# A change to a kernel

A Trainium2 kernel in raw Bass. Each change is traced through the code before it is run; then its result is given, and at the end why.

## The inputs

From the reference program:

~~~python
D_MODEL = 1024
BATCH = 1
SEQ = 128
DEPTH = 2
DEC_BATCH = 1
DEC_SEQ = 512
PAST_LEN = 128
GRID_W = 64
HY_W = 256
HY_ORDER = 2
N_BANDS = 8
POS_EMB = 1 + 2 * N_BANDS
FILT_HID = 64
N_HEADS = 8
Q_LORA = 256
KV_LORA = 128
NOPE_DIM = 64
ROPE_DIM = 32
V_DIM = 64
ROPE_BASE = 10000.0
Q_BLOCK = 128
FN_GROUPS = 4
FN_GROUP_W = 64
FN_W = FN_GROUPS * FN_GROUP_W
N_BRANCH = 3
D_FF = 2816
EPS = 1e-6
IN_COLS = 3 * HY_W + Q_LORA + KV_LORA + ROPE_DIM + FN_W + N_BRANCH * D_MODEL
kernel_name = 'hybrid_hyena_mla_fnet_diffusion_step'
_drawn_inputs = setup_inputs
def setup_inputs(seed: int = 0) -> dict:
    key = jax.random.key(seed)
    ks = jax.random.split(key, 32)
    f32 = jnp.float32
    def nrm(k, shape, scale=1.0):
        return jax.random.normal(k, shape, f32) * scale
    D = D_MODEL
    return {
        'x_prompt': nrm(ks[0], (BATCH, SEQ, D)),
        'x_sample': nrm(ks[1], (DEC_BATCH, DEC_SEQ, D)),
        'cache_ckv': nrm(ks[2], (DEC_BATCH, DEPTH, PAST_LEN, KV_LORA)),
        'cache_krope': nrm(ks[3], (DEC_BATCH, DEPTH, PAST_LEN, ROPE_DIM)),
        'c': nrm(ks[4], (DEC_BATCH, D)),
        'c_ctx': nrm(ks[5], (D,)),
        'w_ada': nrm(ks[6], (DEPTH, D, 9 * D), 0.5 * D ** -0.5),
        'b_ada': nrm(ks[7], (DEPTH, 9 * D), 0.01),
        'norm_g': 1.0 + nrm(ks[8], (DEPTH, 3, D), 0.05),
        'w_ffn_up': nrm(ks[9], (DEPTH, 2, D, 2 * D_FF), D ** -0.5),
        'w_ffn_down': nrm(ks[10], (DEPTH, 2, D_FF, D), D_FF ** -0.5),
        'w_in': nrm(ks[11], (DEPTH, D, IN_COLS), D ** -0.5),
        'hy_conv_w': nrm(ks[12], (DEPTH, 3, 3 * HY_W), 3 ** -0.5),
        'hy_conv_b': nrm(ks[13], (DEPTH, 3 * HY_W), 0.01),
        'hy_filt_w1': nrm(ks[14], (DEPTH, POS_EMB, FILT_HID), POS_EMB ** -0.5),
        'hy_filt_b1': nrm(ks[15], (DEPTH, FILT_HID), 0.1),
        'hy_filt_w2': nrm(ks[16], (DEPTH, FILT_HID, FILT_HID), FILT_HID ** -0.5),
        'hy_filt_b2': nrm(ks[17], (DEPTH, FILT_HID), 0.1),
        'hy_filt_w3': nrm(ks[18], (DEPTH, FILT_HID, 2 * HY_ORDER * HY_W), FILT_HID ** -0.5),
        'hy_skip': nrm(ks[19], (DEPTH, HY_ORDER, HY_W), 0.5),
        'w_hy_out': nrm(ks[20], (DEPTH, HY_W, D), HY_W ** -0.5),
        'q_norm_g': 1.0 + nrm(ks[21], (DEPTH, Q_LORA), 0.05),
        'w_qb': nrm(ks[22], (DEPTH, Q_LORA, N_HEADS * (NOPE_DIM + ROPE_DIM)), Q_LORA ** -0.5),
        'kv_norm_g': 1.0 + nrm(ks[23], (DEPTH, KV_LORA), 0.05),
        'w_kvb': nrm(ks[24], (DEPTH, KV_LORA, N_HEADS * (NOPE_DIM + V_DIM)), KV_LORA ** -0.5),
        'w_mla_o': nrm(ks[25], (DEPTH, N_HEADS * V_DIM, D), (N_HEADS * V_DIM) ** -0.5),
        'w_fnet': nrm(ks[26], (DEPTH, FN_W, D), FN_W ** -0.5),
        'w_out': nrm(ks[27], (DEPTH, D, D), D ** -0.5),
        'final_g': 1.0 + nrm(ks[28], (D,), 0.05),
    }
def setup_inputs(seed=0):
    import zlib
    import numpy as np
    out = dict(_drawn_inputs(seed))
    spreads = {}
    factors = {'cache_ckv': 8.0,
     'cache_krope': 8.0,
     'b_ada': 3.813,
     'hy_conv_b': 23.735,
     'hy_filt_b1': 6.957,
     'hy_filt_b2': 5.897,
     'q_norm_g': 8.0}
    for name, (base, spread) in spreads.items():
        noise = np.random.default_rng([zlib.crc32(name.encode()), seed]).standard_normal(out[name].shape)
        drawn = base * np.exp(spread * noise) if base else spread * noise
        out[name] = __import__('jax').numpy.asarray(drawn.astype(out[name].dtype))
    for name, factor in factors.items():
        out[name] = (out[name] * factor).astype(out[name].dtype)
    return out
~~~

## The kernel

This version passes the check below. Parts that the changes do not touch are left out, as marked.

~~~python
import math
from contextlib import ExitStack
from itertools import accumulate
import numpy as np
import concourse.bass as bass
import concourse.mybir as mybir
F32 = mybir.dt.float32
F32R = mybir.dt.float32r
ALU = mybir.AluOpType
ACT = mybir.ActivationFunctionType
AX = mybir.AxisListType
P = 128
D = 1024
KT = D // P
TL, TC = 512, 128
T = TL + TC
TH = T // 2
DEPTH = 2
# ... lines 19 to 24 left out
QK = NOPE + ROPE
# ... lines 26 to 29 left out
FAST_CHUNKS = [4, 6, 6, 6]
# ... lines 31 to 41 left out
ADA_TILES = 72
# ... lines 43 to 50 left out
HALVES = [[(0, TH, 0)], [(TH, TL, 0), (TL, T, 1)]]
# ... lines 52 to 108 left out
def before(places):
    last, out = {}, []
# ... lines 111 to 161 left out
    _, at, q = PRODUCT_AT[g]
    return at[q, name]
ADA_EARLY = 16
ADA_DOTS = 12
ADA_PLAN = {(0, 0): [0, 0, 2, 2, 2, 2, 1, 1] + [2] * 4 + [2] * 8 + [2] * 4 + [2] * 6 + [1, 1, 0, 0],
# ... lines 167 to 170 left out
ADA_LATE = ADA_EARLY + sum(ADA_PLAN[0, 0])
# ... lines 172 to 235 left out
def first_order():
    orders = [(l, o) for l in range(DEPTH) for o in range(2)]
    ada = [("ada",)]
# ... lines 239 to 257 left out
class Due:
    def __init__(self, start=()):
        self.n = dict(start)
    def __call__(self, sem, k=1):
        self.n[sem.name] = self.n.get(sem.name, 0) + k
        return self.n[sem.name]
    def now(self, sem):
        return self(sem, 0)
def program(nc, x, w_ada, w_up, w_down, w_mix, w_qkv, w_gate, w_proj, w_out, tables, small, cst_in, cvec, feats, par,
            w_first, fpar_in, c_cols, y_out, ckv_out, krope_out):
    ctx = ExitStack()
    with ctx:
        def sem(name):
            return ctx.enter_context(nc.semaphore(name))
# ... lines 272 to 280 left out
        (wlo,), _ = place(base + 4 * KT * T, ("wlo", [P, SLOTS, PANEL], F32R))
        SM0 = at
        (smh, sml, cs_t, pr, ada, gm), at = place(
            at, ("small_hi", [P, NSM], F32R), ("small_lo", [P, NSM], F32R), ("constants", [P, NCST], F32),
            ("params", [P, NPAR], F32), ("ada_t", [P, DEPTH * ADA_TILES, 2], F32), ("norm_scale", [P, 24, 2], F32))
# ... lines 286 to 295 left out
        (sg, hf, acc, sq, tn, cb, adaw), end1 = place(
            W0, ("gate_act", [P, 2, T], F32), ("hidden", [P, 2, T], F32), ("sq_sum", [P, T], F32),
            ("squares", [P, T], F32), ("scaled", [P, 2, T], F32), ("c_rows", [P, 2, D], F32), ("w_ada", [P, 2, D], F32))
        ADAW = end1 - 4 * 2 * D
        (ab2,), _ = place(ADAW, ("start_abs_taps2", [P, 5, HYW], F32))
        (w3b, fpar), _ = place(ADAW, ("start_w3", [P, 4 * HYW], F32), ("filter_params", [P, NFP], F32))
        (early, pieces), _ = place(N0, ("w_ada_early", [P, 4, D], F32), ("w_ada_rows", [P, KT, 4 * P], F32))
        (ab1, hid21), _ = place(N0 + 4 * 8 * D, ("start_abs_taps1", [P, 5, HYW], F32), ("start_filter_hidden1", [P, T], F32))
        (tb0, sd0, smraw), _ = place(
            X0, ("start_tables", [P, 2, 4, 2 * P], F32), ("start_taps", [P, 2, 5, 2 * HYW], F32), ("small_raw", [P, NSM], F32))
        (fqp,), _ = place(X0 + 4 * (16 * P + 20 * HYW + NSM), ("freq_pairs", [P, 2, 2, 2 * HYW], F32))
        (mz0, mz20, mk0, mr0), _ = place(
            W0, ("start_sin_h", [P, T], F32), ("start_sin_z", [P, T], F32), ("start_sin_k", [P, T], F32), ("start_sin_r", [P, T], F32))
        (asd0,), _ = place(N0 + 4 * 4 * D + 4 * 4 * P, ("start_taps_abs", [P, 5, 2 * HYW], F32))
        ada_rows = pieces[0:2, 0, :]
        (sq1, fqo), _ = place(W0, ("squares1", [P, T], F32), ("freq_out", [P, 2, 2 * HYW], F32))
        (hid20, ab0), _ = place(base + 4 * KT * T + 4 * (2 * SLOTS - 1) * PANEL,
                                ("start_filter_hidden", [P, T], F32), ("start_abs_taps0", [P, 5, HYW], F32))
        (ft0,), _ = place(base + 4 * KT * T + 4 * (2 * SLOTS - 1) * PANEL + 4 * T, ("start_features", [P, T], F32))
        (qa, kvr, krr), A0 = place(W0, ("q_low", [P, 2, T], F32), ("kv_low", [P, T], F32), ("k_rope_h2", [P, T], F32))
        (qnh, qnl), _ = place(W0, ("qn_hi", [P, 2, T], F32R), ("qn_lo", [P, 2, T], F32R))
# ... lines 317 to 323 left out
        (fnh,), _ = place(X0, ("fnet_in_hi", [P, 2, T], F32R))
        (fah,), _ = place(X0 + 2 * XT, ("fnet_mid_hi", [P, 5, 512], F32R))
        (fal,), _ = place(XL + 2 * XT, ("fnet_mid_lo", [P, 5, 512], F32R))
        (fnl,), _ = place(XL, ("fnet_in_lo", [P, 2, T], F32R))
        (fq,), _ = place(base + 4 * 10 * HYW, ("filter_freq", [P, 5, 2 * HYW], F32))
        (uh, ul, art), _ = place(base, ("u_hi", [P, 5, HYW], F32R), ("u_lo", [P, 5, HYW], F32R), ("att_scaled", [P, 3, T], F32))
        (more,), _ = place(W0 + 4 * 4 * T, ("raw_more", [P, (RAW_RING - 4 * SLOTS) * BLK], F32))
        (wlo_more,), _ = place(W0 + 4 * 4 * T, ("wlo_more", [P, (RAW_RING - 4 * SLOTS) * BLK], F32R))
        nraw, _ = place(N0 + 4 * KT * T, ("n_sum_raw", [P, KT, T], F32))
# ... lines 333 to 337 left out
        sum_tmp, _ = place(SM0, ("n_sum_tmp", [P, 4, TH], F32))
        (yh,), _ = place(X0 + 2 * XT, ("spec_hi", [P, 10, HYW], F32R))
        (yl,), _ = place(XL + 2 * XT, ("spec_lo", [P, 10, HYW], F32R))
        (asq_q,), _ = place(X0 + 6 * XT, ("att_sq_q", [P, 2, T], F32))
        (asq_kv,), _ = place(XL + 6 * XT, ("att_sq_kv", [P, T], F32))
        (krt0,), _ = place(XL, ("k_rope_tmp", [P, TL], F32))
        (pth, ptl), _ = place(base, ("probs_t_hi", [P, 5, TL], F32R), ("probs_t_lo", [P, 5, TL], F32R))
        (vh, vl, krt), _ = place(SM0, ("v_hi", [P, KEYS], F32R), ("v_lo", [P, KEYS], F32R), ("q_rope_tmp", [P, TL], F32))
# ... lines 346 to 348 left out
        (qh,), _ = place(X0 + 6 * XT, ("q_hi", [P, 2, T], F32R))
        (ql,), _ = place(XL + 6 * XT, ("q_lo", [P, 2, T], F32R))
        gate_out, _ = place(CS0, ("gate_out0", [P, T], F32), ("gate_out1", [P, T], F32))
        (pch, pcl), _ = place(PR0 + 4000, ("ctx_probs_hi", [P, TC], F32R), ("ctx_probs_lo", [P, TC], F32R))
        khs, kls = (kh, kh1), (kl, kl1)
        assert max(end1, end3, end4) <= nc.sbuf_usable_end
        (gb, yc, prod), _ = place(W0, ("gates", [P, 3, 3, T], F32), ("mixed", [P, 2, T], F32), ("branch", [P, T], F32))
        tps = ctx.enter_context(nc.psum_tensor("tile_psum", [P, 2, 2, 512], F32))
# ... lines 357 to 389 left out
        def smat(ap, at, n=P):
            return ap[:, at:at + n]
        loaded, low_loaded = [sem(f"panel_loaded{s}") for s in range(SLOTS)], [sem(f"panel_low_loaded{s}") for s in range(SLOTS)]
        hi_ready, lo_ready = sem("panel_hi_ready"), sem("panel_lo_ready")
# ... lines 394 to 399 stand in the diff
        tile_free = [sem(f"tile_free{s}") for s in range(2)]
        misc_done = [sem(f"misc_done{s}") for s in range(2)]
        misc_free = [sem(f"misc_free{s}") for s in range(2)]
        dve_own = sem("dve_own")
        consts_in, small_in, par_in, fpar_arrived = sem("constants_in"), sem("small_in"), [sem(f"params_in{l}") for l in range(DEPTH)], sem("filter_params_in")
# ... lines 405 to 452 left out
        def releases(places, but=()):
            last = {}
# ... lines 455 to 477 left out
            def tile(self):
                s, self.tiles = self.tiles % 2, self.tiles + 1
                return Slot(s, tile_done[s], tile_free[s], self.due)
# ... lines 481 to 485 left out
        def _(pe):
# ... lines 487 to 516 left out
            def tile():
                return taken(slots.tile()).s
# ... lines 519 to 525 left out
            def all_read(frees):
                for f in frees:
                    pe.wait_ge(f, due.now(f) + 1)
            def xs_of(hi, lo, k):
                return [(hi[:, k, j * TH:(j + 1) * TH], lo[:, k, j * TH:(j + 1) * TH]) for j in range(2)]
            def gemm(p, b0, hi, lo, k0, n, each=None, low=False):
                t = taken(slots.tile())
                for k in range(n):
                    if each is not None:
                        pe.wait_ge(*each(k))
# ... lines 536 to 553 left out
            def coming(sem, n):
                now = due.now(sem)
                due(sem, n)
                return lambda k: (sem, now + (k + 1))
            held, norms_open = {}, {}
            def pair(i, j, n, hi, lo, each=None, mid=None):
# ... lines 560 to 563 left out
                tok = slice(j * TH, (j + 1) * TH)
                for k in range(n):
                    if each is not None:
                        pe.wait_ge(*each(k))
# ... lines 568 to 593 left out
            def from_norm():
                now = due.now(n_ready)
                due(n_ready, 2 * KT)
                return lambda j: lambda k: (n_ready, now + KT * j + k + 1)
            def begin(steps, coming, opened, n, hi, lo):
                for i, j in steps[:6]:
                    late = (i, j) == (1, 0) and not opened
# ... lines 601 to 609 left out
            def ffn(opened=False):
                coming_n = from_norm()
                for c, n in enumerate(CHUNKS):
                    steps = walk(n, first=c == 0)
                    now = due.now(hid_ready)
# ... lines 615 to 624 left out
            fast, groups, sums_done_n = [0], [0], [0]
            def fast_factor(name):
                a, b_ = slice(0, TH), slice(TH, T)
                of = {"P1": (slice(0, 4), a, 0), "P2": (slice(4, 8), a, 1), "P4": (slice(4, 8), b_, 6)}
                if name in of:
                    ks, tok, b = of[name]
# ... lines 631 to 678 left out
            def fast_ffn(last_chunk=3):
                coming_n = from_norm()
                for c, n in enumerate(FAST_CHUNKS):
                    now = due.now(hid_ready)
                    steps = walk(n, first=True)
                    if c == 0:
                        due(hid_ready, 2 * n)
                        begin(steps, coming_n, False, KT, nh, nl)
                        for i, j in steps[6:]:
                            pair(i, j, KT, nh, nl)
                    else:
                        due(hid_ready, n + 1)
                    def hidden(k, j):
                        return hid_ready, now + (steps.index((k, j)) + 1 if c == 0 else k + 1 + (k == n - 1 and j == 1))
                    opened = []
                    def head():
                        p, t = panel_hi(), taken(slots.tile())
                        opened.extend([p, t])
                        held[0] = p
                        for k in range(n - 1):
                            pe.wait_ge(*hidden(k, 0))
                            for b in range(2):
                                for m in range(2):
                                    pe.matmul(tps[:, t.s, m, 0:TH], blk(p, m * n + k)[0], (xh, xl)[b][:, k, 0:TH], start=k == 0 and b == 0, stop=False)
                    def rest():
                        p, t = opened
                        panel_lo(p)
                        for k in range(n - 1):
                            for m in range(2):
                                pe.matmul(tps[:, t.s, m, 0:TH], blk(p, m * n + k)[1], xh[:, k, 0:TH], start=False, stop=False)
                        pe.wait_ge(*hidden(n - 1, 0))
                        for w, x_ in ((0, xh), (0, xl), (1, xh)):
                            for m in range(2):
                                ins = pe.matmul(tps[:, t.s, m, 0:TH], blk(p, m * n + n - 1)[w], x_[:, n - 1, 0:TH], start=False, stop=w == 1)
                        ins.then_inc(t.done, 1)
                    down = walk(4, last=c == 3)
                    if c:
                        fast_up(n, head)
                        rest()
                    for i, j in down[1 if c else 0:2 if c == 3 else 8]:
                        pair(i, j, n, xh, xl, (lambda k: hidden(k, j)) if i == 0 else None)
                    if c == 3:
                        end(down, n, xh, xl)
# ... lines 722 to 816 left out
            for l in range(DEPTH):
# ... lines 818 to 837 left out
                def to_channels_hi(part, ts, take, w_of, small_at, each=None):
                    p = kept_hi()
                    for c in range(2):
                        if part == 0:
                            ts.append((take[c][0], taken(take[c][1]())))
                        for k in range(4):
                            if each is not None and part == 0 and c == 0:
                                pe.wait_ge(*each(k))
# ... lines 846 to 849 left out
                    if each is not None and part == 0:
                        pe.wait_ge(*each(4))
# ... lines 852 to 927 left out
                def low_sums():
                    pe.wait_ge(asq_ready, due(asq_ready, 2))
                    m = taken(slots.tile())
                    for t in range(5):
                        tok = slice(t * P, (t + 1) * P)
# ... lines 933 to 944 left out
                def part_of_gate(f):
                    q, p = f // 2, panel0 + GATE_POS[f // 8]
                    out, b0, tok = tps[:, 1, q % 2, 0:TH], q // 2 % 2 * KT, slice(q % 2 * TH, (q % 2 + 1) * TH)
# ... lines 948 to 970 left out
                for what, n in HEAD_ORDER:
# ... lines 972 to 996 left out
                    elif what == "S":
                        if qt == 0:
                            if h_ % 2:
                                pe.wait_ge(keys_turned, l + 1)
                            pe.wait_ge(keys[h_].free, keys[h_].free_at)
# ... lines 1002 to 1017 left out
                    elif what == "P":
                        for t in (turned, vals):
                            pe.wait_ge(t.free, t.free_at)
# ... lines 1021 to 1046 left out
        def _(sp):
            due = Due()
            at, tiles_in = [0], [0]
            def ada_load(n):
                for _ in range(n):
# ... lines 1052 to 1055 left out
                    if t < ADA_DOTS:
                        if t >= 4:
                            sp.wait_ge(ada_used, t - 3)
                        sp.dma_start(early[:, t % 4, :], w_ada[t]).then_inc(early_in[t % 4], 16)
                    elif t < ADA_EARLY:
                        pass
                    else:
                        sp.wait_ge(ada_used, t - 1)
                        if t == ADA_EARLY:
                            sp.wait_ge(l1_ready, DEPTH * 2)
                        sp.dma_start(adaw[:, t % 2, :], w_ada[t]).then_inc(ada_in[t % 2], 16)
            def load(src):
# ... lines 1068 to 1070 left out
                if p - 8 in FAST_AT:
                    sp.wait_ge(ada_used, ADA_BY[p - 4])
                if KINDS[p] == "fast":
                    g = FAST_OF[p]
                    for half, bs in enumerate(FAST_HALVES):
                        for each in releases([RAW_BEFORE[p][b] for b in bs]):
                            sp.wait_ge(*each)
# ... lines 1078 to 1082 left out
                else:
                    for each in releases(RAW_BEFORE[p] + (HI_BEFORE[p] if KINDS[p] == "kept" else [])):
                        sp.wait_ge(*each)
# ... lines 1086 to 1139 left out
            sp.wait_ge(stored, 2 * 16 * KT + DEPTH * 16)
            sp.wait_ge(krope_stored, DEPTH * 16)
        @block.gpsimd
        def _(pool):
# ... lines 1144 to 1147 left out
            pool.dma_start(smraw[:, :], small).then_inc(small_in, 16)
            pool.dma_start(w3b[:, :], par[1][:, W3:]).then_inc(w3_in[1], 16)
            pool.dma_start(pr[:, 0:W3], par[0][:, 0:W3]).then_inc(par_in[0], 16)
            pool.wait_ge(small_hi, 1)
# ... lines 1152 to 1157 stand in the diff
                    pool.wait_ge(hi_ready, ROUNDED[p])
                    pool.dma_start(t_keep[t, 0], whi[:, s, :].bitcast(F32)).then_inc(table_kept[t], 16)
                    pool.wait_ge(lo_ready, ROUNDED[p])
                    pool.dma_start(t_keep[t, 1], wlo[:, s, :].bitcast(F32)).then_inc(table_kept[t], 16)
                if p in PROJ_AT:
# ... lines 1163 to 1180 left out
                    for m in range(2, KT):
                        if m > 2:
                            pool.wait_ge(y_used, l * KT + m - 2)
                        gates_kept(m)
                        pool.dma_start(gb[:, m % 3], g_keep[m]).then_inc(g_in[m % 3], 16)
                        if m == 3:
# ... lines 1187 to 1195 stand in the diff
            slots = Slots(due)
            at = [0]
            def round_panel():
                p = at[0]
                at[0] += 1
                if p < len(KINDS) and KINDS[p] != "kept":
                    cols = WIDTH.get(KINDS[p], PANEL)
                    act.wait_ge(loaded[p % SLOTS], ARRIVED[p])
                    for each in own_wait(p):
                        act.wait_ge(*each)
                    for b, r, h_, n in spans(p, range(len(RAW_AT[p]))):
                        w = min(cols - b * BLK, n * BLK)
                        ins = act.activation(hi_at(h_, n)[:, 0:w], raw_at(r, n)[:, 0:w], ACT.Copy)
# ... lines 1209 to 1226 left out
            def seen(slot):
                act.wait_ge(slot.done, slot.done_at)
                return slot
            def tile():
                return seen(slots.tile())
# ... lines 1232 to 1235 left out
            def square(m, t=None):
                if t is not None:
                    act.wait_ge(t.free, t.free_at)
                act.activation(sq[:, :], h[:, m, :], ACT.Square).then_inc(sq_out, 1)
            def root(out, width, m, ready):
                act.activation(halves(out), mps[:, m.s, :, 0:TH], ACT.Sqrt, bias=eps, scale=1.0 / width).then_inc(ready, 1)
            hi_made = [0]
            def token_root(j):
# ... lines 1244 to 1246 left out
                act.activation(rs[:, 3 * j:3 * j + 3], mps[:, m, 0, 0:6:2], ACT.Sqrt, bias=eps, scale=1.0 / D).then_inc(rms_out, 1)
# ... lines 1248 to 1257 left out
            def squares_of(i, j):
                t = slots.tile()
                act.wait_ge(t.free, t.free_at)
                act.wait_ge(sq_used, due.now(sq_used))
# ... lines 1262 to 1289 left out
            def ffn(norm, last):
                for c, n in enumerate(CHUNKS):
                    for i, j in walk(n, first=c == 0):
                        t = tile()
                        tok = slice(j * TH, (j + 1) * TH)
                        act.activation(sg[:, i % 2, tok], tps[:, t.s, 0, 0:TH], ACT.Silu).then_inc(sg_out, 1)
                        act.wait_ge(t.free, t.free_at)
                        act.activation(xh[:, i, tok], hf[:, i % 2, tok], ACT.Copy).then_inc(hid_hi, 1)
# ... lines 1298 to 1302 left out
                        if c == 0 and (i, j) == (1, 0):
                            norm_hi(*norm, 1, range(4, KT))
                    if c == 2:
                        into_h_last(*last)
                    else:
                        into_h()
            def split_hi(out, src, ready=op_hi):
                act.activation(out, src, ACT.Copy).then_inc(ready, 1)
            fast = [0]
            def fast_group(g, n):
                p, bs = PANEL_OF[g], FAST_GROUPS[n]
                if n == 0:
                    act.wait_ge(fast_in[0][g % SLOTS], FAST_ARRIVED[p, 0])
                else:
                    act.wait_ge(sums_made, 4 * g + {1: 1, 2: 4, 3: 3}[n])
                for each in releases([HI_BEFORE[p][b] for b in bs]):
                    act.wait_ge(*each)
                for _, r, h_, k in spans(p, bs):
                    ins = act.activation(hi_at(h_, k), raw_at(r, k), ACT.Copy)
                ins.then_inc(fast_hi, 1)
# ... lines 1323 to 1329 stand in the diff
                if g % 6 == 0:
                    act.wait_ge(ada_used, ADA_BY[PANEL_OF[g]])
                act.wait_ge(product, product_at(g, "P1"))
                act.activation(sg[:, g % 2, 0:TH], mps[:, 0, g % 2, 0:TH], ACT.Copy).then_inc(p1_kept, 1)
            def keep_p5(g):
                act.wait_ge(product, product_at(g, "P5"))
                act.activation(hf[:, g % 2, TH:T], mps[:, 1, g % 2, 0:TH], ACT.Copy).then_inc(p5_kept, 1)
            def silu21(g):
                act.wait_ge(product, product_at(g, "P4"))
                act.activation(sg[:, g % 2, TH:T], mps[:, 0, g % 2, 0:TH], ACT.Silu).then_inc(act21, 1)
            def fast_up(n):
                g0 = fast[0]
                fast[0] += n
                def hidden_hi(q, tok=slice(0, T)):
                    act.wait_ge(both_hidden, due(both_hidden))
                    act.activation(xh[:, q, tok], hf[:, (g0 + q) % 2, tok], ACT.Copy).then_inc(hid_hi, 1)
                for q in range(n):
                    g = g0 + q
                    if q + 1 < n:
                        fast_group(g + 1, 0)
                        keep_p1(g)
                        fast_group(g + 1, 1)
# ... lines 1352 to 1355 left out
                    if q + 1 < n:
                        fast_group(g + 1, 2)
# ... lines 1358 to 1361 left out
                    if q + 1 < n:
                        fast_group(g + 1, 3)
                    if q:
                        hidden_hi(q - 1)
                hidden_hi(n - 1, slice(0, TH))
                silu21(g0 + n - 1)
                hidden_hi(n - 1, slice(TH, T))
                round_panel()
# ... lines 1370 to 1376 stand in the diff
                            t = tile()
                            tok = slice(j * TH, (j + 1) * TH)
                            act.activation(sg[:, i % 2, tok], tps[:, t.s, 0, 0:TH], ACT.Silu).then_inc(sg_out, 1)
                            act.wait_ge(t.free, t.free_at)
                            act.activation(xh[:, i, tok], hf[:, i % 2, tok], ACT.Copy).then_inc(hid_hi, 1)
                            if (i, j) in turn_of(n, first=True):
                                round_panel()
                            if (i, j) == (0, 0):
                                norm_hi(*norm, 1, range(4))
                            if (i, j) == (1, 0):
                                norm_hi(*norm, 1, range(4, KT))
                            if (i, j) == (2, 1):
                                sum_to_hi(0)
                            if (i, j) == (3, 0):
                                sum_to_hi(2)
                    else:
                        fast_up(n)
                    if c == 3:
                        before_last()
# ... lines 1396 to 1410 stand in the diff
            def first_small():
                act.wait_ge(small_in, due(small_in, 16))
                split_hi(smh[:, :], smraw[:, :], small_hi)
            def first_filter(l, o, f):
                m = tile()
                if f < 4:
                    if l or o:
                        act.wait_ge(fq_kept[f], 32 * (2 * l + o))
                    act.activation(fqp[:, f, :, :], tps[:, m.s, :, :], ACT.Copy).then_inc(m.free, 1)
                    act.wait_ge(m.free, m.free_at)
# ... lines 1421 to 1425 left out
                act.activation(fqo[:, o, :], tps[:, m.s, 0, :], ACT.Copy).then_inc(m.free, 1)
                act.wait_ge(m.free, m.free_at)
# ... lines 1428 to 1463 left out
            act.activation(ada_rows[:, :], tps[0:2, t.s, 0, :], ACT.Copy).then_inc(t.free, 1)
# ... lines 1465 to 1469 left out
            first = {"taps": lambda *which: slots.misc(), "turned": slots.misc, "norms": lambda *which: slots.tile(), "filter": first_filter,
                     "sums": first_sums, "spread": lambda a, b: norm_hi(0, 0, 0, range(a, b)), "abs": first_abs, "max": nothing, "small": first_small,
                     "square": first_square, "add": nothing, "round": round_panel, "chain": lambda: sin(hid21), "signs": nothing, "ada": nothing}
# ... lines 1473 to 1476 left out
            for l in range(DEPTH):
                def before_mixer():
                    act.dma_start(pr[:, :], par[l]).then_inc(par_in[l], 16)
# ... lines 1480 to 1486 stand in the diff
                    t = tile()
                    for c in range(2):
                        split_hi(fnh[:, c, j * TH:(j + 1) * TH], tps[:, t.s, c, 0:TH])
                def hyena_in(j):
                    t = tile()
                    for c in range(2):
                        for bank, c0, c1, t0, t1, g in SEGMENTS[1:] if j else SEGMENTS[:1]:
                            ins = act.activation(upad[:, c, t0 + 1 + 2 * g:t1 + 1 + 2 * g], tps[:, t.s, c, c0:c1], ACT.Copy)
                            ins.then_inc(t.free if c and g == j else conv_in, 1)
                def q_in(j):
                    t = tile()
                    for c in range(2):
                        ins = act.activation(qa[:, c, j * TH:(j + 1) * TH], tps[:, t.s, c, 0:TH], ACT.Copy)
# ... lines 1500 to 1511 left out
                act.wait_ge(n_ready, due.now(n_ready))
# ... lines 1513 to 1533 left out
                act.activation(halves(kvr[:, :]), tile2(t), ACT.Copy).then_inc(t.free, 1)
                act.wait_ge(t.free, t.free_at)
                low_squares()
                t = tile()
                act.activation(halves(krr[FHID:P, :]), tps[FHID:P, t.s, :, 0:TH], ACT.Copy).then_inc(t.free, 1)
                round_panel()
                act.wait_ge(t.free, t.free_at)
# ... lines 1541 to 1554 left out
                def forward(o, f):
# ... lines 1556 to 1558 left out
                    if (o, f) == (1, 2):
                        act.wait_ge(fn_lo[0].free, fn_lo[0].free_at)
# ... lines 1561 to 1564 left out
                def low_sums():
                    m = tile()
                    act.activation(lrs[:, 0:5], tps[:, m.s, 0, 0:10:2], ACT.Sqrt, bias=eps, scale=1.0 / (2 * P))
                    act.activation(lrs[:, 5:10], tps[:, m.s, 0, 10:20:2], ACT.Sqrt, bias=eps, scale=1.0 / P).then_inc(m.free, 1)
# ... lines 1569 to 1604 left out
                def gate_job(q):
# ... lines 1606 to 1608 left out
                    act.activation(gate_out[q // 2 % 2][:, q % 2 * TH:(q % 2 + 1) * TH], tps[:, 1, q % 2, 0:TH], ACT.Copy).then_inc(fill_free, 1)
# ... lines 1610 to 1624 left out
                for what, n in HEAD_ORDER:
                    h_, qt = n // 5, n % 5
                    if what == "Q":
# ... lines 1628 to 1631 left out
                        act.activation(qf[Q, TL:T], mps[Q, t.s, 1, TL - TH:TH], ACT.Copy).then_inc(q_copy, 1)
# ... lines 1633 to 1640 left out
                    elif what == "QS":
                        act.wait_ge(q_roped, due(q_roped))
                        split_hi(qh[ROWS[n % 2], n % 2, :], qf[ROWS[n % 2], :])
                        if n == 1:
                            act.wait_ge(keys_cleared, l + 1)
                            act.activation(kh1[ROPE_AT[1], :], kh[ROPE_AT[0], :].bitcast(F32), ACT.Copy)
                            act.activation(kl1[ROPE_AT[1], :], kl[ROPE_AT[0], :].bitcast(F32), ACT.Copy).then_inc(keys_turned, 1)
# ... lines 1648 to 1650 left out
                    elif what == "S":
# ... lines 1652 to 1654 left out
                        act.activation(keys_of(probs(n), qt), scores(m.s, qt), ACT.Exp, bias=stat[:, 3 + c:4 + c],
                                       scale=QK ** -0.5, accum_out=stat[:, 6 + c:7 + c]).then_inc(m.free, 1)
# ... lines 1657 to 1662 left out
                    elif what == "P":
                        t = seen(slots.head_tile())
                        rows = slice((n % 2) * VD, (n % 2 + 1) * VD)
                        split_hi(xh[rows, 2 + n // 2, :], flat(tps, t.s)[rows, 0:T])
                    elif what == "F":
# ... lines 1668 to 1673 left out
                for m in range(KT):
# ... lines 1675 to 1678 left out
                    for _ in PROJECTIONS:
                        slots.tile()
                    act.wait_ge(y_done, due(y_done))
# ... lines 1682 to 1688 stand in the diff
            due = Due()
            slots = Slots(due)
            at, tiles_done, made = [0], [0], [0]
# ... lines 1692 to 1701 left out
            def split_half(b):
                p = at[0]
                at[0] += b
                if p < len(KINDS):
                    r, half = p % SLOTS, WIDTH.get(KINDS[p], PANEL) // 2
                    cols = slice(b * half, (b + 1) * half)
# ... lines 1708 to 1721 left out
            def seen(slot):
                dve.wait_ge(slot.done, slot.done_at)
                return slot
            def tile():
                return seen(slots.tile())
# ... lines 1727 to 1734 left out
            def add_square():
                dve.wait_ge(sq_out, due(sq_out))
                dve.tensor_tensor(acc[:, :], acc[:, :], sq[:, :], ALU.add).then_inc(sq_used, 1)
# ... lines 1738 to 1745 left out
            def normalise(layer, i, j, m, ks):
                def scale(k):
# ... lines 1748 to 1760 left out
                for k in ks:
# ... lines 1762 to 1765 left out
                    if k + 1 == KT:
                        dve.sem_inc(m.free, 1)
# ... lines 1768 to 1781 left out
            def ada_tiles(n):
                for _ in range(n):
# ... lines 1784 to 1794 left out
                    dve.scalar_tensor_tensor(out=junk_at[0], in0=w, scalar=1.0, in1=cb[:, 0, :], op0=ALU.mult, op1=ALU.mult,
                                             accum_out=ada[:, t, 0:1]).then_inc(ada_half, 1)
                    dve.scalar_tensor_tensor(out=w, in0=w, scalar=1.0, in1=cb[:, 1, :], op0=ALU.mult, op1=ALU.mult,
                                             accum_out=ada[:, t, 1:2]).then_inc(ada_used, 1)
            def section(layer, j):
                sec = slice(layer * ADA_TILES + 8 * j, layer * ADA_TILES + 8 * j + 8)
                b_ada = cst("b_ada")[:, sec].unsqueeze(2).broadcast_to([P, 8, 2])
                dve.wait_ge(ada_used, sec.stop)
# ... lines 1803 to 1810 left out
            def ada_step(n):
                for _ in range(n):
                    ada_tiles(1)
                    if tiles_done[0] == ADA_DOTS:
                        tiles_done[0] = ADA_EARLY
                        dve.sem_inc(ada_used, ADA_EARLY - ADA_DOTS)
# ... lines 1817 to 1819 left out
            def sum_squares(i, j):
                tok = slice(j * TH, (j + 1) * TH)
# ... lines 1822 to 1829 left out
                if i == 3:
                    dve.sem_inc(sum_ready, 1)
            def update(section, i, j):
                t = tile()
                for m in range(2):
                    for a, b, g in HALVES[j]:
                        hs = h[:, 2 * i + m, a:b]
                        ins = dve.scalar_tensor_tensor(out=hs, in0=tps[:, t.s, m, a - j * TH:b - j * TH],
                                                       scalar=ada[:, l * ADA_TILES + 8 * section + 2 * i + m, g:g + 1],
                                                       in1=hs, op0=ALU.mult, op1=ALU.add)
                ins.then_inc(t.free, 1)
                dve.wait_ge(t.free, t.free_at)
# ... lines 1842 to 1880 left out
            def ffn(f, norm, m1, last):
                plan = ADA_PLAN[0, 0]
                for c, n in enumerate(CHUNKS):
                    for i, j in walk(n, first=c == 0):
                        t = tile()
                        tok = slice(j * TH, (j + 1) * TH)
                        dve.wait_ge(sg_out, due(sg_out))
                        dve.tensor_tensor(hf[:, i % 2, tok], sg[:, i % 2, tok], tps[:, t.s, 1, 0:TH], ALU.mult).then_inc(t.free, 1)
                        dve.wait_ge(t.free, t.free_at)
# ... lines 1890 to 1902 left out
                    plan = plan[n + 4:]
                return m1
            fast = [0]
            def weight_sum(g, out, a, b):
# ... lines 1907 to 1911 left out
                if n != 2:
                    for each in releases([RAW_BEFORE[p][out]]):
                        dve.wait_ge(*each)
# ... lines 1915 to 1926 left out
            def fast_sum11(g):
# ... lines 1928 to 1930 left out
                dve.tensor_tensor(y, y, tps[:, slots.tiles % 2, g % 2, 0:TH], ALU.add).then_inc(sum11, 1)
            def fast_sum22(g):
# ... lines 1933 to 1935 left out
                dve.tensor_tensor(y, y, mps[:, 0, g % 2, 0:TH], ALU.add).then_inc(sum22, 1)
            def fast_sum12(g):
# ... lines 1938 to 1940 left out
                dve.tensor_tensor(y, y, mps[:, 1, g % 2, 0:TH], ALU.add).then_inc(sum12, 1)
            def fast_up(n, plan):
                g0 = fast[0]
                fast[0] += n
                def hidden(q, tok=slice(0, T)):
# ... lines 1946 to 1948 left out
                    dve.wait_ge(*((act11, g + 1) if tok.stop == TH else (act21, g + 1)))
                    y = hf[:, g % 2, tok]
                    dve.tensor_tensor(y, sg[:, g % 2, tok], y, ALU.mult).then_inc(both_hidden, 1)
# ... lines 1952 to 2003 left out
            def fast_ffn(l, f, norm, m1, last):
                add, sub = ALU.add, ALU.subtract
                h11, h12, h21, h22 = [n_block(m, k, nh) for m in range(2) for k in range(2)]
                l11, l12, l21, l22 = [n_block(m, k, nl) for m in range(2) for k in range(2)]
                plan, section = ADA_PLAN[l, f], 2 if f == 0 else 8
                junk_at[0] = junk
                for c, n in enumerate(FAST_CHUNKS):
                    if c:
                        fast_up(n, plan)
                    else:
                        for i, j in walk(n, first=True):
                            t = tile()
                            tok = slice(j * TH, (j + 1) * TH)
                            dve.wait_ge(sg_out, due(sg_out))
                            dve.tensor_tensor(hf[:, i % 2, tok], sg[:, i % 2, tok], tps[:, t.s, 1, 0:TH], ALU.mult).then_inc(t.free, 1)
                            dve.wait_ge(t.free, t.free_at)
                            lo_part(xl[:, i, tok], hf[:, i % 2, tok], xh[:, i, tok], hid_ready, hid_hi)
                            if (i, j) in turn_of(n, first=True):
# ... lines 2022 to 2024 left out
                                ada_step(plan[i])
                            if (i, j) == (0, 0):
                                normalise(*norm, 1, m1, range(4))
                            if (i, j) == (1, 0):
                                normalise(*norm, 1, m1, range(4, KT))
                            if (i, j) == (0, 1):
                                n_sum(0, [(h21, add, h22), (add, l21), (add, l22)])
                            if (i, j) == (1, 1):
                                n_sum(2, [(h21, sub, h11), (add, l21), (sub, l11)])
                            if (i, j) == (2, 1):
                                n_sum(1, [(sub, h11), (sub, l11)], sum_raw[0])
                                n_sum_low(0)
# ... lines 2037 to 2048 stand in the diff
                            n_sum(3, [(h12, sub, sum_raw[1]), (add, l12)])
                            n_sum_low(1)
                        elif c == 0 and i == 1:
                            n_sum_low(3)
                        if i == 2:
                            at[0] += 6
                            weight_sum(fast[0], 2, 4, 0)
                            weight_sum(fast[0], 4, 4, 5)
                            weight_sum(fast[0], 3, 0, 4)
                            weight_sum(fast[0], 6, 1, 3)
                            fast_low(fast[0], 0)
                        elif i == 3:
                            for k in range(1, 4):
                                fast_low(fast[0], k)
                        ada_step(plan[n + i])
                    plan = plan[n + 4:]
            decay = cst("decay")
            R, R2 = slice(NOPE, QK), slice(QK, P)
            rope = cst("rope")
            def chain_in(bias):
                m = misc()
                dve.tensor_scalar(halves(mz20[:, :]), mps[:, m.s, :, 0:TH], bias, None, ALU.add).then_inc(m.free, 1)
                dve.wait_ge(m.free, m.free_at)
# ... lines 2072 to 2097 left out
            def first_taps(l, o, t, n):
# ... lines 2099 to 2107 left out
                dve.sem_inc(m.free, 1)
# ... lines 2109 to 2115 left out
            def norms(l, o):
                m = tile()
                iv = inv[:, 8 * l + 4 * o:8 * l + 4 * o + 4]
                dve.tensor_scalar(iv, tps[:, m.s, 0, 0:8:2], EPS, None, ALU.add).then_inc(m.free, 1)
                dve.wait_ge(m.free, m.free_at)
                dve.reciprocal(iv, iv).then_inc(l1_ready, 1)
                dve.wait_ge(l1_ready, due(l1_ready))
            for f in tile_free + misc_free + [q_split]:
                dve.sem_inc(f, 1)
# ... lines 2125 to 2141 left out
            def first_turned():
                m = misc()
                dve.tensor_copy(ada[:, ADA_DOTS:ADA_EARLY, :].rearrange("p t g -> p (t g)"), mps[:, m.s, 0, 0:8]).then_inc(m.free, 1)
                dve.wait_ge(m.free, m.free_at)
            dve.wait_ge(consts_in, due(consts_in, 16))
            def first_add(pair):
                for m in range(2):
                    dve.wait_ge(sq_out, due(sq_out))
                    dve.tensor_tensor(acc[:, :], acc[:, :], squares[m][:, :], ALU.add).then_inc(sq_used, 1)
                    dve.wait_ge(sq_used, due(sq_used))
                if pair == 3:
                    dve.sem_inc(sum_ready, 1)
                    dve.sem_inc(sum_ready, 1)
# ... lines 2155 to 2171 left out
            for l in range(DEPTH):
# ... lines 2173 to 2178 left out
                def fnet_lo(j):
                    t = tile()
                    tok = slice(j * TH, (j + 1) * TH)
# ... lines 2182 to 2198 left out
                for c in range(6):
                    if c == 0:
                        dve.wait_ge(conv_in, due(conv_in, 4))
                        dve.wait_ge(t10.free, t10.free_at)
                        dve.wait_ge(t11.free, t11.free_at)
                    elif c > 1:
                        t = slots.tile()
                        dve.wait_ge(conv_in, due(conv_in, 2))
                        dve.wait_ge(t.free, t.free_at)
# ... lines 2208 to 2231 left out
                dve.sem_inc(v_ready, 1)
                dve.sem_inc(v_ready, 1)
# ... lines 2234 to 2256 left out
                def forward(o, f):
# ... lines 2258 to 2266 left out
                    dve.wait_ge(m.free, m.free_at)
                    dve.tensor_tensor(yf[:, f % 2, 0:HYW], p1[:, 0, :], p2[:, 1, :], ALU.subtract)
                    dve.tensor_tensor(yf[:, f % 2, HYW:], p2[:, 0, :], p1[:, 1, :], ALU.add).then_inc(freq_ready, 1)
# ... lines 2270 to 2284 left out
                def inverse(o):
# ... lines 2286 to 2306 left out
                    for c, t in enumerate(tiles):
                        v = hyx[:, 4 + c, :]
                        dve.wait_ge(t.free, t.free_at)
# ... lines 2310 to 2312 left out
                def low_sums():
                    m = slots.tile()
                    dve.wait_ge(m.free, m.free_at)
                    dve.reciprocal(lrr[:, 0:10], lrs[:, 0:10]).then_inc(low_inv, 1)
                    due(low_inv)
                def low_spread():
                    for rows, k0, g in (((kvr[:, :],), 2, "kv_g"), ((qa[:, 0, :], qa[:, 1, :]), 0, "q_g")):
# ... lines 2320 to 2324 left out
                        dve.sem_inc(m.free, 1)
                        if k0 == 2:
# ... lines 2327 to 2329 left out
                            dve.tensor_tensor(kro[R, TC:T], kro[R, TC:T], krt0[R, :], ALU.add).then_inc(krope_ready, 1)
# ... lines 2331 to 2337 left out
                dve.wait_ge(z_new, due.now(z_new) + 2)
# ... lines 2339 to 2423 left out
    def odd(n, at, scale=1.0):
# ... lines 2425 to 2451 left out
def constants():
# ... lines 2453 to 2459 left out
    tok = np.arange(TL)
# ... lines 2461 to 2480 left out
def lay_out(inp):
# ... lines 2482 to 2484 left out
    w_ada = inp["w_ada"].reshape(DEPTH, D, ADA_TILES, P).transpose(0, 2, 3, 1).reshape(DEPTH * ADA_TILES, P, D)
# ... lines 2486 to 2570 left out
~~~

## The check

Each version is built for the chip and then run in the instruction-level simulator with its race detector on. The run must end, and the outputs must be finite and agree with the reference within bounds. A version can fail by a data race, a semaphore race, a deadlock, NaN or inf, wrong values, a read of memory that it has not written, or a refusal by the build. The simulator fills memory that was never written with NaN and refuses most reads of bytes that still belong to an earlier tile. The race detector takes semaphore waits and drains, with what follows from them, as order. Queue order serves between TensorE's matmuls and transposes, except in the row-tile case below; on another engine it does not order a compute instruction's write after an earlier compute instruction's read, whatever the distance. It also counts as data races, when nothing orders them, two engines on one PSUM bank and 32-partition quadrant, reads included; two matmuls from different row tiles of one tiling mode into one bank and quadrant; and two Pool instructions in which different Q7 cores both read or both write the same 16 partitions, the cores being counted from each operand's start partition. A wait on an engine's compute instruction covers its earlier compute instructions. Most reads of SBUF or PSUM bytes last written under another tensor's name are refused, padding included.

## Change 1, to the kernel above

~~~diff
--- before.py
+++ after.py
@@ -394,6 +394,7 @@
         early_in, piece_in = [sem(f"ada_early_in{k}") for k in range(4)], [sem(f"ada_rows_in{k}") for k in range(2)]
         cols_in, cols_on, turned_out, w3_in = sem("c_cols_in"), sem("c_cols_silu"), sem("ada_turned"), [sem(f"w3_in{l}") for l in range(DEPTH)]
         ada_late = [sem(f"ada_late_in{k}") for k in range(2)]
+        h_staged, h_added = sem("h_parts_staged"), sem("h_parts_added")
         ada_in, ada_used = [sem(f"ada_in{k}") for k in range(2)], sem("ada_used")
         ada_half = sem("ada_half_done")
         tile_done = [sem(f"tile_done{s}") for s in range(2)]
@@ -1152,6 +1153,34 @@
             pool.dma_start(sm_keep[0], smh[:, :].bitcast(F32)).then_inc(small_kept, 16)
             pool.wait_ge(small_split, 1)
             pool.dma_start(sm_keep[1], sml[:, :].bitcast(F32)).then_inc(small_kept, 16)
+            late = [ADA_LATE]
+            def ada_loads(n):
+                for _ in range(n):
+                    t = late[0]
+                    if t == DEPTH * ADA_TILES:
+                        return
+                    late[0] += 1
+                    pool.wait_ge(ada_used, t - 1)
+                    pool.dma_start(adaw[:, t % 2, :], w_ada[t]).then_inc(ada_late[t % 2], 16)
+            def add_to_h(i, j):
+                tok = slice(j * TH, (j + 1) * TH)
+                pool.wait_ge(h_staged, due(h_staged))
+                pool.dma_start(h[:, 2 * i:2 * i + 2, tok], hf[:, :, tok], accum_op=ALU.add).then_inc(h_added, 16)
+                due(h_added, 16)
+            def fast_ffn(l, f):
+                plan = ADA_PLAN[l, f]
+                for c, n in enumerate(FAST_CHUNKS):
+                    if 0 < c < 3:
+                        pool.wait_ge(h_added, due.now(h_added))
+                    for q in range(n):
+                        ada_loads(plan[q])
+                    for i in range(4):
+                        if c < 3:
+                            add_to_h(i, 0)
+                        ada_loads(plan[n + i])
+                        if c < 3:
+                            add_to_h(i, 1)
+                    plan = plan[n + 4:]
             for p, kind in enumerate(KINDS):
                 if kind == "prepare":
                     s, t = p % SLOTS, PREPARE_OF[p]
@@ -1187,9 +1216,11 @@
                             pool.dma_start(h[:, :, :], h_keep).then_inc(h_back, 16)
                     if l == 0:
                         pool.wait_ge(y_done, KT)
-                        for t in range(ADA_LATE, DEPTH * ADA_TILES):
-                            pool.wait_ge(ada_used, t - 1)
-                            pool.dma_start(adaw[:, t % 2, :], w_ada[t]).then_inc(ada_late[t % 2], 16)
+                        ada_loads(2)
+                        fast_ffn(0, 1)
+                        fast_ffn(1, 0)
+                    else:
+                        fast_ffn(1, 1)
         @block.scalar
         def _(act):
             due = Due()
@@ -1323,7 +1354,21 @@
             def silu11(g):
                 act.wait_ge(sum11, g + 1)
                 act.activation(sg[:, g % 2, 0:TH], sg[:, g % 2, 0:TH], ACT.Silu).then_inc(act11, 1)
+            def stage_h(l, section, i, j):
+                t = tile()
+                if i:
+                    act.wait_ge(h_added, due.now(h_added) - 16)
+                for m in range(2):
+                    for a, b, g in HALVES[j]:
+                        ins = act.activation(hf[:, m, a:b], tps[:, t.s, m, a - j * TH:b - j * TH], ACT.Copy,
+                                             scale=ada[:, l * ADA_TILES + 8 * section + 2 * i + m, g:g + 1])
+                ins.then_inc(t.free, 1)
+                act.wait_ge(t.free, t.free_at)
+                act.sem_inc(h_staged, 1)
+                due(h_added, 16)
             def keep_u2(g):
+                if g % 6 == 0:
+                    act.wait_ge(h_added, due.now(h_added))
                 act.wait_ge(product, product_at(g, "P6"))
                 act.activation(hf[:, g % 2, 0:TH], mps[:, 0, g % 2, 0:TH], ACT.Copy).then_inc(u2_kept, 1)
             def keep_p1(g):
@@ -1370,7 +1415,7 @@
             def sum_to_hi(i):
                 act.wait_ge(n_sums, due(n_sums))
                 act.activation(sum_hi[i], sum_raw[i], ACT.Copy).then_inc(n_sum_hi, 1)
-            def fast_ffn(norm, last, before_last):
+            def fast_ffn(l, section, norm, last, before_last):
                 for c, n in enumerate(FAST_CHUNKS):
                     if c == 0:
                         for i, j in walk(n, first=True):
@@ -1396,15 +1441,20 @@
                         into_h_last(*last)
                         continue
                     for i, j in walk(4):
-                        slots.tile()
                         if j == 0 and i < 2:
                             round_panel()
                         elif j == 0 and i == 2:
                             at[0] += 6
-                            for k in range(4):
-                                fast_group(fast[0], k)
+                            fast_group(fast[0], 0)
+                        elif i == 2:
+                            fast_group(fast[0], 1)
                         if c == 0 and (i, j) in ((0, 0), (0, 1)):
                             sum_to_hi(1 if j == 0 else 3)
+                        stage_h(l, section, i, j)
+                        if (i, j) == (2, 1):
+                            fast_group(fast[0], 2)
+                        elif (i, j) == (3, 0):
+                            fast_group(fast[0], 3)
             def sin(hidden):
                 act.wait_ge(sin_in, due(sin_in))
                 act.activation(hidden[:, :], mr0[:, :], ACT.Sin).then_inc(sin_out, 1)
@@ -1480,7 +1530,7 @@
                     a_, b_ = CST["rope"]
                     act.dma_start(cs_t[:, a_:b_], cst_in[:, a_:b_]).then_inc(rope_back, 16)
                 if l:
-                    fast_ffn((l, 0), (l, 1), before_mixer)
+                    fast_ffn(l, 2, (l, 0), (l, 1), before_mixer)
                 else:
                     ffn((l, 0), (l, 1))
                 def fnet_hi(j):
@@ -1682,7 +1732,7 @@
                     split_hi(nh[:, m, :], yc[:, m % 2, :], hi_out)
                 due(n_ready, KT)
                 into_h_last(l, 2)
-                fast_ffn((l, 2), (l + 1, 0), lambda: None)
+                fast_ffn(l, 8, (l, 2), (l + 1, 0), lambda: None)
             act.wait_ge(c_kept, 16)
         @block.vector
         def _(dve):
@@ -2037,12 +2087,15 @@
                             if (i, j) == (3, 0):
                                 n_sum_low(2)
                     if c == 3:
+                        dve.wait_ge(h_added, due(h_added, 16 * 24))
                         return into_h_last(section, plan[n:], *last)
                     junk_at[0] = junk_down
                     for i, j in walk(4):
-                        update(section, i, j)
+                        t = slots.tile()
                         if j:
                             continue
+                        if c == 0 and i == 0:
+                            seen(t)
                         if i < 2:
                             split_panel()
                         if c == 0 and i == 0:
~~~

### Trace

1. Hunks in order.
 - New semaphores `h_staged` and `h_added`.
 - Pool gains `ada_loads`, `add_to_h` (an accumulating DMA from `hf` into `h`, +16 on `h_added`) and `fast_ffn`.
 - Pool's single late loop over `w_ada` becomes `ada_loads(2)`, `fast_ffn(0, 1)`, `fast_ffn(1, 0)`, and `fast_ffn(1, 1)` for l=1.
 - ACT gains `stage_h`: `tps` scaled by `ada` into `hf`, then `t.free` and `h_staged`. `keep_u2` gains a wait on `h_added`.
 - ACT `fast_ffn` takes `l, section`, calls `stage_h` eight times per chunk below 3, and spreads the four `fast_group` calls.
 - The ACT callers pass sections 2 and 8.
 - DVE drops `update` in chunks 0 to 2, keeps its tile count with `slots.tile()`, and waits for 16*24 on `h_added` before `into_h_last`.

2. Operand legality. The DMA is issued from `pool`, and the Trainium skill's DMA page ties accumulate to SWDGE. Both sides are F32 in SBUF: `h[:, 2i:2i+2, tok]` and `hf[:, :, tok]`, each [P, 2, TH]. The partition dimension is outermost. The activation reads PSUM and takes a [P,1] scale. All of this is legal.

3. Pool's late tile loads. The first two are `t = ADA_LATE` and `ADA_LATE+1`, behind `ada_used >= t - 1`. After that, Pool loads `plan[q]` and `plan[n+i]` tiles where DVE runs `ada_step` with the same entries, staying two ahead. A load at step i waits for DVE's step i. DVE has no wait of its own on `h_added` inside chunks 0 to 2, and where it follows ACT's waits (through `fast_hi` and `u2_kept`) they ask only for DMAs behind loads of earlier DVE steps, so Pool's place between `add_to_h(i, 0)` and `add_to_h(i, 1)` closes no cycle. The third sequence stops at `DEPTH * ADA_TILES`.

4. Tile release. `update` used to give `t.free`; `stage_h` now gives it once after the last copy and waits for it. DVE takes `t = slots.tile()` without incrementing, so there is one increment per tile. The counts keep pace: ACT's old bare `slots.tile()` is replaced by the `tile()` inside `stage_h`. At (0,0) of chunk 0, DVE calls `seen(t)`, which keeps its order behind PE's reads before it changes the norm sums.

5. Is `hf` free when chunk 0 starts staging? Its last users are ACT's copy to `xh` and DVE's `lo_part`, which gives `hid_ready`. PE waits on `hid_ready` before the down tile and ACT waits on `slot.done`. That orders the first staging write.

6. Totals. Each fast FFN makes 3 chunks × 8 = 24 DMAs, 384 increments. DVE's wait is 384, then 768, then 1152. ACT's `keep_u2` waits for the full total so far at g%6==0, which fits chunks 1, 2 and 3 with 6 groups each: 128, 256, 384 in the first FFN. Pool waits for 128 and 256 before the adds of chunks 1 and 2, so two accumulates into the same h bytes are separated. Each of these values needs every DMA issued so far, and a full total cannot be reached with one missing.

7. The remaining wait, `act.wait_ge(h_added, due.now(h_added) - 16)` for i ≥ 1. First FFN, chunk 0:
 - stage (0,0): no wait; afterwards ACT's due = 16. DMA 1 reads `hf[:, :, 0:TH]`.
 - stage (0,1): no wait; due = 32. DMA 2 reads `hf[:, :, TH:T]`.
 - stage (1,0): waits for 32-16 = 16, then writes `hf[:, :, 0:TH]`, which DMA 1 reads.
 - stage (1,1): waits for 32, needs DMA 2; DMA 3 may be in flight.
 - stage (3,1): due = 112, waits for 96, needs DMA 6; DMA 7 may be in flight.

8. Can DMA 2 be in flight with DMA 1 unfinished? Pool issues DMA 1 after `h_staged` 1 and DMA 2 after `h_staged` 2. Between them stands only `ada_loads(plan[n + i])`, whose wait is on `ada_used`, a DVE count. No wait on `h_added` separates them, since Pool's comes only with `if 0 < c < 3`, once per chunk. ACT's (0,1) does not wait for DMA 1 either. So both can be in flight, on one semaphore.

9. Does the shared Pool queue order the completions? The Trainium skill's DMA page says that DMAs of one engine run on up to 16 SDMA engines that finish independently. It says that with two DMAs in flight on one semaphore a wait for the earlier's count can be met partly by the later's completions, and it asks for one semaphore per in-flight slot. Here value 16 can come from a mix of DMA 1's and DMA 2's increments. ACT then overwrites `hf[:, :, 0:TH]` while DMA 1 may still read it. The other two-deep streams (`ada_late[t % 2]`, `early_in[t % 4]`, `g_in[m % 3]`) each hold a semaphore per slot; this stream has one.

10. Could another line hold ACT until DMA 1 is done? Before (1,0), ACT runs `round_panel()`, with waits on panel arrival and releases. In (0,1) it runs `sum_to_hi(3)`, which waits for DVE's `n_sums`. DVE has no wait on `h_added` before chunk 3, and PE has none among its printed lines. Nothing printed carries DMA 1's completion to ACT.

11. `ada` as a scale read by ACT: written by DVE in `section`, whose writes and the waits behind them are left out, as is the moment at which sections 2 and 8 are made. This stays open and carries no weight.

12. Spread `fast_group` calls: groups 0 to 3 keep their order. Group 1 waits for `sums_made` 4g+1, group 2 for 4g+4, group 3 for 4g+3. DVE makes the sums at i==2, j==0, without waiting for ACT's later tiles in the printed part. `stage_h(2, 0)` now precedes group 1, and it needs only PE's tile and earlier DMAs. No cycle appears.

13. Weighing. Capacities, totals, tile counts and load order close. The fault is the partial wait on `h_added`, first met at stage (1,0) of chunk 0 in the first fast FFN. It is a wait that increments of two unordered DMAs can meet. The overwrite of `hf` follows from it, so the semaphore race is the expected first report. The residual doubt is whether the checker treats DMAs from one Pool queue as completing in order.

Verdict before the run: it fails with a semaphore race (chance of passing: 22 in 100).

### Result

The version failed with a semaphore race.

~~~text
SemaphoreRace: Pool (I-23793) increments semaphore 122:h_parts_added from 16 to 32 and is not ordered after Activation (I-25455)'s wait for it >= 16, which can be met by Pool (I-23789) (incremented it to 16) and also by this update: on hardware the wait may pass after either.
~~~

## Trying a fix

Steps 7 to 9 found this fault. Pool's I-23789 and I-23793 are DMAs 1 and 2; I-25455 is ACT's wait for 16 on `h_parts_added` in `stage_h(1, 0)`. One semaphore per token half is needed, with each reuse of `hf` waiting for that half's full count.

~~~diff
--- before.py
+++ after.py
@@ -395,5 +395,5 @@
         cols_in, cols_on, turned_out, w3_in = sem("c_cols_in"), sem("c_cols_silu"), sem("ada_turned"), [sem(f"w3_in{l}") for l in range(DEPTH)]
         ada_late = [sem(f"ada_late_in{k}") for k in range(2)]
-        h_staged, h_added = sem("h_parts_staged"), sem("h_parts_added")
+        h_staged, h_added = sem("h_parts_staged"), [sem(f"h_parts_added{j}") for j in range(2)]
         ada_in, ada_used = [sem(f"ada_in{k}") for k in range(2)], sem("ada_used")
         ada_half = sem("ada_half_done")
@@ -1166,11 +1166,12 @@
                 tok = slice(j * TH, (j + 1) * TH)
                 pool.wait_ge(h_staged, due(h_staged))
-                pool.dma_start(h[:, 2 * i:2 * i + 2, tok], hf[:, :, tok], accum_op=ALU.add).then_inc(h_added, 16)
-                due(h_added, 16)
+                pool.dma_start(h[:, 2 * i:2 * i + 2, tok], hf[:, :, tok], accum_op=ALU.add).then_inc(h_added[j], 16)
+                due(h_added[j], 16)
             def fast_ffn(l, f):
                 plan = ADA_PLAN[l, f]
                 for c, n in enumerate(FAST_CHUNKS):
                     if 0 < c < 3:
-                        pool.wait_ge(h_added, due.now(h_added))
+                        for f in h_added:
+                            pool.wait_ge(f, due.now(f))
                     for q in range(n):
                         ada_loads(plan[q])
@@ -1358,5 +1359,5 @@
                 t = tile()
                 if i:
-                    act.wait_ge(h_added, due.now(h_added) - 16)
+                    act.wait_ge(h_added[j], due.now(h_added[j]))
                 for m in range(2):
                     for a, b, g in HALVES[j]:
@@ -1366,8 +1367,9 @@
                 act.wait_ge(t.free, t.free_at)
                 act.sem_inc(h_staged, 1)
-                due(h_added, 16)
+                due(h_added[j], 16)
             def keep_u2(g):
                 if g % 6 == 0:
-                    act.wait_ge(h_added, due.now(h_added))
+                    for f in h_added:
+                        act.wait_ge(f, due.now(f))
                 act.wait_ge(product, product_at(g, "P6"))
                 act.activation(hf[:, g % 2, 0:TH], mps[:, 0, g % 2, 0:TH], ACT.Copy).then_inc(u2_kept, 1)
@@ -2088,5 +2090,6 @@
                                 n_sum_low(2)
                     if c == 3:
-                        dve.wait_ge(h_added, due(h_added, 16 * 24))
+                        for f in h_added:
+                            dve.wait_ge(f, due(f, 16 * 12))
                         return into_h_last(section, plan[n:], *last)
                     junk_at[0] = junk_down
~~~

Each half now has at most one DMA in flight: its next DMA follows `h_staged`, which follows ACT's wait for the previous one. Each fast FFN adds 12 × 16 = 192 per half, matching the waits of Pool, ACT and DVE. No wait needs a later DMA than before, so no new cycle should arise. The risk is a hidden fault in left-out lines: DVE's scratch place, the ordering of `ada`, or `keep_p5` writing `hf` before `keep_u2` has waited. Chance of passing: 72 in 100.

The patched version failed with a data race.

~~~text
RaceCondition: Single-core race (core 0)
WRITE(hidden_70) without proper synchronization with prior op READ(hidden_70) that updates h_parts_added1 to 64, but this WRITE only waited on h_parts_added1 >= 48. The prior op is SDMA packets on SWDGE queue 0 (qPoolDynamic) engines 0,1,2,3,4,5,6,7,8,9,10,11,12,13,14,15 (#68 on engine 0).
Prior Instruction I-23811 :  PL DMACopy wait:S[h_parts_staged]>=8 out=[dt.float32@h_49_set+4160:[[5120, 128], [640, 2], [1, 320]]] in=[dt.float32@hidden_70_set+320:[[1280, 128], [640, 2], [1, 320]]] queue=qPoolDynamic mode=Copy oob_is_err=True cce_op=AluOpType.add single_packet=False ant_dge_precooked=False  update:S[h_parts_added1]+=16
[cut]
~~~

### A second try, on top of the first

The semaphore race is gone; a data race it hid now shows. I-23811 waits for `h_staged` 8, so it is DMA (3,1) of chunk 0: it reads `hf[:, :, TH:T]` and brings `h_parts_added1` to 64. The writer, cut from the message, had waited only for 48, which `stage_h(3, 1)` waits for. Likely it is `keep_p5` at g = 0, which writes `hf[:, g % 2, TH:T]` after waiting only for `product`. The change put its full wait in `keep_u2` alone, and the left-out part of `fast_up` likely calls `keep_p5` first. The wait must stand before ACT's first write to either half of `hf`. At the start of ACT's `fast_up` it covers both keeps, whatever their order; the copy in `keep_u2` then becomes needless. DVE's sums likely read those copies first.

~~~diff
--- before.py
+++ after.py
@@ -1369,7 +1369,4 @@
                 due(h_added[j], 16)
             def keep_u2(g):
-                if g % 6 == 0:
-                    for f in h_added:
-                        act.wait_ge(f, due.now(f))
                 act.wait_ge(product, product_at(g, "P6"))
                 act.activation(hf[:, g % 2, 0:TH], mps[:, 0, g % 2, 0:TH], ACT.Copy).then_inc(u2_kept, 1)
@@ -1388,4 +1385,6 @@
                 g0 = fast[0]
                 fast[0] += n
+                for f in h_added:
+                    act.wait_ge(f, due.now(f))
                 def hidden_hi(q, tok=slice(0, T)):
                     act.wait_ge(both_hidden, due(both_hidden))
~~~

ACT reaches `fast_up` after all eight stagings and all four `fast_group` calls, so Pool's last DMA of the chunk needs only DVE's steps, whose inputs ACT has already made. The earlier wait should close no cycle, and the counts stay 64, 128 and 192 per half. Both halves are then free before ACT writes them. What remains is a left-out writer of `hf` on DVE, or a fault in later chunks that this race hid. Chance of passing: 77 in 100.

The patched version passed the check.

The runs confirm both faults and this repair, though it was not run on a chip. The patch cures them: staging still goes through Pool. That `keep_p5` was the writer and runs before `keep_u2` was a guess at left-out lines; no run names it. ACT gives up an overlap: the first `fast_group` and `keep_p1` of each `fast_up`, which do not write `hf`, now also wait for the chunk's last DMAs.

## Why change 1 failed

The rule for the first fault comes from the Trainium skill's DMA page: completions of two in-flight DMAs on one semaphore mix, so a count that leaves out one of them does not show that the other is done. Before the change `update` added to `h` on DVE, and no printed DMA read `hf`.

The second fault has another rule: a wait orders only what comes after it. The full wait stood in `keep_u2`, so a write of `hf` that ran earlier was held only back to `stage_h`'s last wait, which leaves out the DMA just issued. The write must come after that DMA's own read.

A chip could be harmed by either: the 16 SDMA engines finish independently, so `hf` could be overwritten while a DMA still reads it, and `h` would then gain wrong data. Not run on a chip.

The trace in hindsight. The forecast before the first run was right. Steps 8 and 9 decided it.

Step 7 is false in "waits for 32, needs DMA 2" and "waits for 96, needs DMA 6": 32 of a possible 48, and 96 of a possible 112, can be made up partly from DMA 3 or DMA 7. Step 9 is false in "The other two-deep streams": `early_in[t % 4]` has four slots and `g_in[m % 3]` three.

Step 6 weighed only `keep_u2` and did not ask about `keep_p5`, which writes `hf[:, g % 2, TH:T]`. The second run showed that some write came before the full wait; the call order of the two is left out. In the patched version the wait stands at the start of `fast_up`. The first result settles the doubt about Pool queue order in step 13. Step 11 rested on left-out lines.

To carry over. When a change adds a stream of DMAs on one semaphore, check each wait for less than the total issued so far. If a later DMA's increments are ordered neither after that wait nor after the increments it counts, they can meet it: give each slot its own semaphore, or order the later DMA. Then check that a wait that covers each DMA stands before the first write to any byte that this DMA reads.
